# A change to a kernel

A Trainium2 kernel in raw Bass for eight cores. Each change is traced through the code before it is run; then its result is given, and at the end why.

## The reference

~~~python
import jax, jax.numpy as jnp
from jax import lax
import numpy as np
D_MODEL = 1024
BATCH = 8
SEQ = 2048
DEPTH = 2
DEC_BATCH = 128
DEC_SEQ = 4
PAST_LEN = 16384
PAGE_SIZE = 128
N_META = 16
GLA_HEADS = 4
GLA_DK = D_MODEL // 2
GLA_DV = D_MODEL
GLA_DKH = GLA_DK // GLA_HEADS
GLA_DVH = GLA_DV // GLA_HEADS
GATE_RANK = 16
GATE_TAU = 16.0
GLA_CHUNK = 64
POOL_WIDTH = D_MODEL // 2
POOL_WINDOWS = (2, 4, 8, 16)
POOL_GROUPS = len(POOL_WINDOWS)
POOL_GW = POOL_WIDTH // POOL_GROUPS
POOL_BUF = max(POOL_WINDOWS) - 1
N_BRANCH = 2
EPS = 1e-6
IN_SIZES = (GLA_DK, GLA_DK, GLA_DV, GLA_DV, POOL_WIDTH, POOL_WIDTH, GATE_RANK, N_BRANCH * D_MODEL)
IN_OFFSETS = tuple(int(o) for o in np.cumsum(IN_SIZES)[:-1])
IN_COLS = int(sum(IN_SIZES))
kernel_name = "gla_pool_hybrid_step"
def rmsnorm(x, g):
    xf = x.astype(jnp.float32)
    y = xf * lax.rsqrt(jnp.mean(xf * xf, axis=-1, keepdims=True) + EPS)
    return (y * g.astype(jnp.float32)).astype(x.dtype)
def gla_chunk_step(S, chunk):
    q, k, v, la = chunk
    qf = q.astype(jnp.float32)
    kf = k.astype(jnp.float32)
    vf = v.astype(jnp.float32)
    b = jnp.cumsum(la, axis=2)
    C = q.shape[2]
    causal = jnp.tril(jnp.ones((C, C), dtype=bool))
    diff = b[:, :, :, None, :] - b[:, :, None, :, :]
    decay = jnp.exp(jnp.where(causal[None, None, :, :, None], diff, -jnp.inf))
    A = jnp.einsum('bhid,bhjd,bhijd->bhij', qf, kf, decay)
    o = jnp.einsum('bhij,bhjv->bhiv', A, vf) + jnp.einsum('bhid,bhdv->bhiv', qf * jnp.exp(b), S)
    bC = b[:, :, -1:, :]
    kd = kf * jnp.exp(bC - b)
    S_new = jnp.exp(bC[:, :, 0, :])[..., None] * S + jnp.einsum('bhjd,bhjv->bhdv', kd, vf)
    return S_new, o
def gla_scan(q, k, v, la, S0, chunk):
    B, L, H, _ = q.shape
    DV = v.shape[-1]
    n = L // chunk
    def to_chunks(t):
        return t.reshape(B, n, chunk, H, t.shape[-1]).transpose(1, 0, 3, 2, 4)
    S, o = lax.scan(gla_chunk_step, S0.astype(jnp.float32),
                    (to_chunks(q), to_chunks(k), to_chunks(v), to_chunks(la)))
    o = o.transpose(1, 0, 3, 2, 4).reshape(B, L, H, DV)
    return o, S
def pool_mix(u_ext, n_prev, pos0, w_pool, scale):
    B, T, C = u_ext.shape
    L = T - n_prev
    uf = u_ext.astype(jnp.float32)
    cs = jnp.concatenate([jnp.zeros((B, 1, C), jnp.float32), jnp.cumsum(uf, axis=1)], axis=1)
    idx = n_prev + np.arange(L)
    pos = pos0 + np.arange(L)
    hi = cs[:, idx + 1]
    u_new = uf[:, n_prev:]
    outs = []
    for g, w in enumerate(POOL_WINDOWS):
        sl = slice(g * POOL_GW, (g + 1) * POOL_GW)
        lo = cs[:, np.maximum(idx + 1 - w, 0), sl]
        cnt = jnp.asarray(np.minimum(w, pos + 1), jnp.float32)[None, :, None]
        z = (hi[..., sl] - lo) / cnt - u_new[..., sl]
        outs.append(jnp.einsum('blc,cd->bld', z, w_pool[g].astype(jnp.float32)))
    return jnp.concatenate(outs, axis=-1) * scale.astype(jnp.float32)
def run_layer(h, prompt, S0, buf, norm_g, w_in, w_alpha, b_alpha, gla_gain, w_a,
              pool_w, pool_scale, w_b, b_merge, w_out):
    B, L, _ = h.shape
    dt = h.dtype
    xn = rmsnorm(h, norm_g)
    z = xn @ w_in
    q, k, v, ga, u, gb, alow, mg = jnp.split(z, IN_OFFSETS, axis=-1)
    q = q.reshape(B, L, GLA_HEADS, GLA_DKH) * (GLA_DKH ** -0.5)
    k = k.reshape(B, L, GLA_HEADS, GLA_DKH)
    v = v.reshape(B, L, GLA_HEADS, GLA_DVH)
    la = jax.nn.log_sigmoid(alow.astype(jnp.float32) @ w_alpha.astype(jnp.float32)
                            + b_alpha.astype(jnp.float32)) / GATE_TAU
    la = la.reshape(B, L, GLA_HEADS, GLA_DKH)
    if prompt:
        S_meta = jnp.zeros((B, GLA_HEADS, GLA_DKH, GLA_DVH), jnp.float32)
        o_m, S1 = gla_scan(q[:, :N_META], k[:, :N_META], v[:, :N_META], la[:, :N_META], S_meta, N_META)
        o_r, S_new = gla_scan(q[:, N_META:], k[:, N_META:], v[:, N_META:], la[:, N_META:], S1, GLA_CHUNK)
        o = jnp.concatenate([o_m, o_r], axis=1)
        y_pool = pool_mix(u, 0, 0, pool_w, pool_scale)
        buf_new = u[:, -POOL_BUF:]
    else:
        o, S_new = gla_scan(q, k, v, la, S0, L)
        u_ext = jnp.concatenate([buf.astype(u.dtype), u], axis=1)
        y_pool = pool_mix(u_ext, POOL_BUF, PAST_LEN, pool_w, pool_scale)
        buf_new = u_ext[:, -POOL_BUF:]
    o = o * lax.rsqrt(jnp.mean(o * o, axis=-1, keepdims=True) + EPS)
    o = o * gla_gain.astype(jnp.float32).reshape(GLA_HEADS, GLA_DVH)
    o = o.reshape(B, L, GLA_DV) * jax.nn.silu(ga.astype(jnp.float32))
    ya = o.astype(dt) @ w_a
    yb = (y_pool * jax.nn.silu(gb.astype(jnp.float32))).astype(dt) @ w_b
    gates = jax.nn.sigmoid(mg.astype(jnp.float32) + b_merge.astype(jnp.float32))
    s_a, s_b = jnp.split(gates, N_BRANCH, axis=-1)
    merged = (s_a * ya.astype(jnp.float32) + s_b * yb.astype(jnp.float32)).astype(dt)
    return h + merged @ w_out, S_new, buf_new
def setup_inputs(seed: int = 0) -> dict:
    key = jax.random.key(seed)
    ks = jax.random.split(key, 18)
    f32 = jnp.float32
    nrm = lambda k, s, sc: jax.random.normal(k, s, f32) * sc
    return {
        "x_prompt": nrm(ks[0], (BATCH, SEQ, D_MODEL), 1.0),
        "x_sample": nrm(ks[1], (DEC_BATCH, DEC_SEQ, D_MODEL), 1.0),
        "state_gla": nrm(ks[2], (DEPTH, DEC_BATCH, GLA_HEADS, GLA_DKH, GLA_DVH), 1.0),
        "state_pool": nrm(ks[3], (DEPTH, DEC_BATCH, POOL_BUF, POOL_WIDTH), 1.0),
        "meta_tokens": nrm(ks[4], (N_META, D_MODEL), 1.0),
        "norm_g": 1.0 + nrm(ks[5], (DEPTH, D_MODEL), 0.02),
        "w_in": nrm(ks[6], (DEPTH, D_MODEL, IN_COLS), D_MODEL ** -0.5),
        "w_alpha": nrm(ks[7], (DEPTH, GATE_RANK, GLA_DK), GATE_RANK ** -0.5),
        "b_alpha": 2.0 + nrm(ks[8], (DEPTH, GLA_DK), 0.5),
        "gla_gain": 1.0 + nrm(ks[9], (DEPTH, GLA_DV), 0.02),
        "w_a": nrm(ks[10], (DEPTH, GLA_DV, D_MODEL), GLA_DV ** -0.5),
        "pool_w": nrm(ks[11], (DEPTH, POOL_GROUPS, POOL_GW, POOL_GW), POOL_GW ** -0.5),
        "pool_scale": 1.0 + nrm(ks[12], (DEPTH, POOL_WIDTH), 0.02),
        "w_b": nrm(ks[13], (DEPTH, POOL_WIDTH, D_MODEL), POOL_WIDTH ** -0.5),
        "b_merge": nrm(ks[14], (DEPTH, N_BRANCH * D_MODEL), 0.02),
        "w_out": nrm(ks[15], (DEPTH, D_MODEL, D_MODEL), D_MODEL ** -0.5),
        "final_norm_g": 1.0 + nrm(ks[16], (D_MODEL,), 0.02),
    }
def reference(x_prompt, x_sample, state_gla, state_pool, meta_tokens, norm_g, w_in, w_alpha,
              b_alpha, gla_gain, w_a, pool_w, pool_scale, w_b, b_merge, w_out, final_norm_g):
    B = x_prompt.shape[0]
    meta = jnp.broadcast_to(meta_tokens[None].astype(x_prompt.dtype), (B, N_META, D_MODEL))
    hp = jnp.concatenate([meta, x_prompt], axis=1)
    hs = x_sample
    sg_p, sp_p, sg_s, sp_s = [], [], [], []
    for l in range(DEPTH):
        lw = (norm_g[l], w_in[l], w_alpha[l], b_alpha[l], gla_gain[l], w_a[l],
              pool_w[l], pool_scale[l], w_b[l], b_merge[l], w_out[l])
        hp, S_p, buf_p = run_layer(hp, True, None, None, *lw)
        hs, S_s, buf_s = run_layer(hs, False, state_gla[l], state_pool[l], *lw)
        sg_p.append(S_p)
        sp_p.append(buf_p)
        sg_s.append(S_s)
        sp_s.append(buf_s)
    y_prompt = rmsnorm(hp[:, N_META:], final_norm_g)
    y_sample = rmsnorm(hs, final_norm_g)
    return (y_prompt, y_sample, jnp.stack(sg_p), jnp.stack(sp_p), jnp.stack(sg_s), jnp.stack(sp_s))
~~~

## The kernel

This version passes the check below. Parts that the changes do not touch are left out, as marked.

~~~python
import contextlib
import numpy as np
import concourse.bass as bass
import concourse.mybir as mybir
from concourse.bass_utils import run_bass_kernel_spmd
F32 = mybir.dt.float32
BF16 = mybir.dt.bfloat16
AF = mybir.ActivationFunctionType
ALU = mybir.AluOpType
D = 1024
NL = 2
SEQ = 2048
# ... lines 13 to 15 left out
NS = NSS * TS
NMETA = 16
NM = NS + NMETA
NT = SEQ // 128 + 1
T = NM + SEQ
EPS = 1e-6
WIN = (2, 4, 8, 16)
C_Q, C_K, C_V, C_GA, C_U, C_GB, C_AL, C_MG = 0, 512, 1024, 2048, 3072, 3584, 4096, 4112
CHT = ((0, 1, 2, 3), (4, 5, 6), (7, 8, 9), (10, 11, 12), (13, 14, 15, 16))
NCH = len(CHT)
def t_off(t):
    return 0 if t == 0 else NM + (t - 1) * 128
def t_len(t):
    return NM if t == 0 else 128
# ... lines 30 to 40 stand in the diff
CF_CAUS = 128
CF_MASKM = 256
CF_INVCNT = CF_MASKM + NM
CF_ROWMASK = CF_INVCNT + 64
CF_SPLIT = CF_ROWMASK + 17
# ... lines 46 to 52 stand in the diff
    ENGS = ("pe", "act", "dve", "pool", "sp")
    debug_tags = False
    def __init__(self):
        self.ops = []
# ... lines 57 to 74 left out
    def add(self, eng, fn, r=(), w=(), dma=False, after=(), cost=300.0, lat=150.0, attach=False, tset=None):
# ... lines 76 to 116 left out
        self.ops.append(dict(eng=eng, fn=fn, deps=deps, dma=dma, token=None, cost=float(cost), lat=float(lat),
                             tag=tag, dk=dk if self.debug_tags else None, ctx=getattr(self, "ctx", None),
                             attach=attach, tset=tset))
        return i
    def list_schedule(self):
# ... lines 122 to 126 left out
        for i, op in enumerate(ops):
            for d, kind in op["deps"].items():
# ... lines 129 to 131 left out
                succ[d].append((i, soft))
                npred[i] += 1
        ready_t = [0.0] * n
        done_t = [0.0] * n
        start_t = [0.0] * n
        engs = list(self.ENGS)
# ... lines 138 to 144 stand in the diff
                heapq.heappush(pend[ops[i]["eng"]], (0.0, i))
        nsched = 0
        order = []
        last_on = {}
        while nsched < n:
            best = None
            for e in engs:
                T = free_t[e]
                while pend[e] and pend[e][0][0] <= T:
                    heapq.heappush(avail[e], heapq.heappop(pend[e])[1])
                if avail[e]:
                    st_, idx = T, avail[e][0]
                elif pend[e]:
                    st_, idx = pend[e][0]
# ... lines 159 to 162 left out
            st_, idx, e = best
# ... lines 164 to 169 left out
            if self.debug_tags:
                cd = None
                for d_ in op["deps"]:
                    if cd is None or done_t[d_] > done_t[cd]:
                        cd = d_
                op["st"] = st_
                op["crit"] = cd if (cd is not None and done_t[cd] >= st_ - 1e-6) else ("eng", last_on.get(e))
                last_on[e] = idx
# ... lines 178 to 186 stand in the diff
                    cur_set[0] = op["tset"]
                    cst += 1280.0
                free_t[e] = st_ + cst
                done_t[idx] = st_ + cst + op["lat"]
            order.append(idx)
            nsched += 1
            for j, soft in succ[idx]:
# ... lines 194 to 254 left out
    def emit(self, nc):
        self.finalize()
        ops = self.ops
        with contextlib.ExitStack() as st:
            sems = {}
            for e in self.ENGS:
                sems[("eng", e)] = st.enter_context(nc.semaphore("s_" + e))
            for k in range(N_SP_SEMS):
                sems[("dma", "sp", k)] = st.enter_context(nc.semaphore("dsp_%d" % k))
            for k in range(N_POOL_SEMS):
                sems[("dma", "pool", k)] = st.enter_context(nc.semaphore("dpl_%d" % k))
            block = st.enter_context(nc.Block())
            def run_engine(ename, eng):
                seen = {}
                for op in ops:
# ... lines 270 to 285 left out
                    if op["token"] is not None:
                        sk, val = op["token"]
                        inst.then_inc(sems[sk], 16 if op["dma"] else 1)
# ... lines 289 to 294 left out
            def _(e):
                run_engine("pe", e)
            @block.scalar
            def _(e):
                run_engine("act", e)
            @block.vector
            def _(e):
                run_engine("dve", e)
            @block.gpsimd
            def _(e):
                run_engine("pool", e)
            @block.sync
            def _(e):
                run_engine("sp", e)
def make_consts():
# ... lines 310 to 321 left out
    inv = np.zeros((4, NMETA), np.float32)
    for g, w in enumerate(WIN):
        for p in range(NMETA):
            inv[g, p] = 1.0 / min(w, p + 1)
# ... lines 326 to 332 stand in the diff
    nc = bass.Bass("TRN2", target_bir_lowering=False)
    def din(name, shape, dt=F32):
        return nc.dram_tensor(name, list(shape), dt, kind="ExternalInput").ap()
    def dout(name, shape, dt=F32):
        return nc.dram_tensor(name, list(shape), dt, kind="ExternalOutput").ap()
    xp = din("xp", [SEQ, D])
# ... lines 339 to 356 left out
    with contextlib.ExitStack() as st:
        def sb(name, shape, dt):
            return st.enter_context(nc.sbuf_tensor("sb_" + name, list(shape), dt))
        XN = sb("XN", [128, 8 * T], BF16)
        OT = sb("OT", [128, 8 * T], BF16)
        YP = sb("YP", [128, 4 * T], BF16)
        MB = sb("MB", [128, 4 * T], F32)
        RG = sb("RG", [128, RING * 512], BF16)
        class Region:
# ... lines 366 to 368 left out
            def take(self, n, dt=F32, at=None):
                nb = n * (4 if dt == F32 else 2)
                o = self.pos if at is None else at
                end = (o + nb + 255) // 256 * 256
                assert end <= self.size, (self.name, end)
                self.pos = end
                ap = self.t[:, o // 4:(o + nb) // 4]
                if dt != F32:
                    ap = ap.bitcast(dt)
                return ap, ["%s%d" % (self.name, g) for g in range(o // 256, end // 256)]
        X = Region("X", 25600)
        Y = Region("Y", 20480)
        ident_f = sb("ident_f", [128, 128], F32)
        ident_bf = sb("ident_bf", [128, 128], BF16)
        mask = sb("mask", [128, 128], BF16)
        maskm = sb("maskm", [128, NM], BF16)
        rm0 = sb("rm0", [128, C_LEN[0]], BF16)
# ... lines 386 to 396 stand in the diff
        rst = sb("rst", [128, 24], F32)
        ebc = sb("ebc", [128, 8], F32)
        ebcm = sb("ebcm", [128, 34], F32)
        gst = sb("gst", [128, 24], F32)
# ... lines 401 to 411 stand in the diff
        on, on_k = X.take(1024, BF16)
# ... lines 413 to 428 stand in the diff
        ob_pos = [0] * NCH
        def ob(c, n, name, dt=F32):
            o = 8 * C_OFF[c] + 2 * C_LEN[c] + ob_pos[c]
            nb = 2 * n if dt == F32 else n
            ob_pos[c] += (nb + 15) // 16 * 16
            assert ob_pos[c] <= 6 * C_LEN[c]
            ap = OT[:, o:o + nb]
# ... lines 436 to 445 left out
        am, am_k = sA[:, 0:NSS * 19], sA_k
        bm, bm_k = sB[:, 0:NSS * 19], sB_k
        sptok, sptok_k = ob(3, 1024, "sptok")
        zT = [ob(4, 512, "zT%d" % i, BF16) for i in range(2)]
# ... lines 450 to 463 stand in the diff
        hbx = {t: X.take(1024, at=(t - 4) * 4096) for t in range(4, 8)}
        banks = [st.enter_context(nc.psum_tensor("bank%d" % i, [128, 512], F32)) for i in range(8)]
        for i in range(8):
            S.exclusive.add("B%d" % i)
        bpos = {"P": 0, "G": 0}
        pools = {"P": (0, 1, 2, 3), "G": (4, 5, 6, 7)}
        def bank(p):
            ids = pools[p]
            i = ids[bpos[p] % len(ids)]
            bpos[p] += 1
            S.bank_gen[i] = S.bank_gen.get(i, 0) + 1
            return banks[i], "B%d@%d" % (i, S.bank_gen[i])
        def bfv(b):
            return b[:, 0:512].bitcast(BF16)
# ... lines 478 to 482 left out
        def mm(out, lhsT, rhs, start, stop, r, w, sgc=False):
            N = fsz(rhs)
            c = max(N, 128 if N > 8 else 64) / 2.4 + 3.0
            if lhsT.dtype == F32:
                c *= 4.0
            return S.add("pe", lambda e: e.matmul(out, lhsT=lhsT, rhs=rhs, start=start, stop=stop,
                                                  skip_group_check=sgc), r=r, w=w, cost=c, lat=300.0, attach=True)
        def tr(out, in_, ident, r, w):
            c = 58.0 if in_.dtype != F32 else 200.0
            return S.add("pe", lambda e: e.transpose(out, in_, ident), r=r, w=w, cost=c, lat=300.0, attach=True)
        def act(out, in_, func, r, w, bias=None, scale=None, accum_out=None):
# ... lines 494 to 506 left out
        def ecost(eng, n_, f=1.0):
# ... lines 508 to 510 left out
        def tt(eng, out, in0, in1, op, r, w, cost=None):
            return S.add(eng, lambda e: e.tensor_tensor(out=out, in0=in0, in1=in1, op=op), r=r, w=w,
                         cost=cost or ecost(eng, fsz(out)), lat=150.0)
        def ts(eng, out, in0, s1, r, w, s2=None, op0=ALU.mult, op1=None):
            c = ecost(eng, fsz(out), 0.62)
            if op1 is None:
                return S.add(eng, lambda e: e.tensor_scalar(out=out, in0=in0, scalar1=s1, scalar2=None, op0=op0),
                             r=r, w=w, cost=c, lat=150.0)
            return S.add(eng, lambda e: e.tensor_scalar(out=out, in0=in0, scalar1=s1, scalar2=s2, op0=op0, op1=op1),
                         r=r, w=w, cost=c, lat=150.0)
        def stt(out, in0, scalar, in1, op0, op1, r, w):
            return S.add("dve", lambda e: e.scalar_tensor_tensor(out=out, in0=in0, scalar=scalar, in1=in1, op0=op0,
                                                                 op1=op1), r=r, w=w, cost=ecost("dve", fsz(out)),
                         lat=150.0)
        def cp(eng, out, in_, r, w):
            if eng == "act":
                return act(out, in_, AF.Copy, r, w)
            return S.add(eng, lambda e: e.tensor_copy(out=out, in_=in_), r=r, w=w,
                         cost=ecost(eng, fsz(out), 0.7 if eng == "dve" else 1.0), lat=150.0)
        def memset(eng, ap, val, w, r=()):
            return S.add(eng, lambda e: e.memset(ap, val), r=r, w=w, cost=ecost(eng, fsz(ap)))
        def dma(out, in_, r, w, eng="sp", after=(), **kw):
            nb = 1
            for d_ in list(out.shape):
                nb *= int(d_)
# ... lines 536 to 545 stand in the diff
        def xn_tile(t, kc):
            c = CHUNK_OF[t]
            o = 8 * C_OFF[c] + kc * C_LEN[c] + t_off(t) - C_OFF[c]
            return XN[:, o:o + t_len(t)]
        def xn_keys(c):
            return ["xn%d" % t for t in CHT[c]]
# ... lines 552 to 554 left out
        def b_keys(c, h):
            return ["mb%d_%d" % (c, 2 * h), "mb%d_%d" % (c, 2 * h + 1)]
# ... lines 557 to 568 left out
        wdma = []
        def wload(l, src, width, at, cells=0, after=()):
            n_ = max(cells, (width + 511) // 512)
            assert at + n_ <= RING
            ks = ["R%d" % i for i in range(at, at + n_)]
            ap = RG[:, at * 512:(at + n_) * 512]
            wdma.append(dma(ap[:, 0:width], wpk[l][:, src:src + width], r=[], w=ks, eng="pool", after=after,
                            max_dma_last_dim=4096))
            return ap, ks
        def proj(dst, wcell, wk, c, bk, kcs=8, w0=0, m=128):
# ... lines 579 to 586 stand in the diff
        memset("dve", rmp[:, :], 1.0, w=["rm"])
        memset("dve", rmp[:, :].rearrange("p (a b) -> p a b", b=128)[:, :, 0:1], 0.0, w=["rm"], r=["rm"])
        memset("dve", rm0[:, :], 1.0, w=["rm"])
        memset("dve", rm0[:, 0:NS].rearrange("p (a b) -> p a b", b=TS)[:, :, 0:1], 0.0, w=["rm"], r=["rm"])
        memset("dve", rm0[:, NS:NS + 1], 0.0, w=["rm"], r=["rm"])
        memset("dve", rm0[:, NM:C_LEN[0]].rearrange("p (a b) -> p a b", b=128)[:, :, 0:1], 0.0, w=["rm"], r=["rm"])
        def consts():
# ... lines 594 to 600 stand in the diff
        def build_wst(l, eng):
            ks = ["ob_sA", "ob_sB", "ob_uw0", "ob_uw1"]
            wf = uw[0][0][:, 0:512]
            rr = uw[1][0][:, 0:512]
            wb0 = sA[:, 0:256].bitcast(BF16)
            wb1 = sB[:, 0:256].bitcast(BF16)
            dma(wf, wal8[l], r=[], w=ks)
# ... lines 608 to 613 left out
            tt(eng, wst[:, :], wst[:, :], wb1, ALU.add, r=ks + ["wst"], w=["wst"])
            ts(eng, wb1, rr, splitm[:, 2:3], r=ks + ["inv"], w=ks, s2=1.0, op1=ALU.mult)
            tt(eng, wst[:, :], wst[:, :], wb1, ALU.add, r=ks + ["wst"], w=["wst"])
        cnt = {"hb": 0, "xs": 0, "unit": 0, "z": 0, "S": 0, "B": 0, "mrg": 0, "sin": 0}
        def rsqrt_small(buf, key, src, dst, n, cols_n, scale):
            ts("pool", buf[0:n, dst:dst + cols_n], buf[0:n, src:src + cols_n], scale, r=[key], w=[key], s2=EPS,
               op0=ALU.mult, op1=ALU.add)
# ... lines 621 to 627 stand in the diff
            if l < 0 and t in hbx:
                h_ap, hk = hbx[t]
            else:
                h_ap, hk = hb[cnt["hb"] % 4]
                cnt["hb"] += 1
            half = [hk[0:8], hk[8:16]]
            hm = ["hbm"] if t == 0 and l <= 0 else []
            if l <= 0:
                if t == 0:
                    S.alias(["hbm"], hk)
# ... lines 638 to 645 stand in the diff
                to = t_off(t) - C_OFF[c]
                for b in range(2):
                    b_, bk_ = bank("P")
                    for kc in range(8):
                        mm(b_[0:n, 0:512], m_blk(c, kc)[:, to:to + n],
                           wo[kc // 2][0][:, (kc % 2) * 1024 + b * 512:(kc % 2) * 1024 + (b + 1) * 512], kc == 0,
                           kc == 7, r=wo[kc // 2][1] + ["mb%d_%d" % (c, kc)], w=[bk_])
# ... lines 653 to 665 left out
            if l < NL - 1:
# ... lines 667 to 671 left out
                bt, btk = bank("G")
                btb = bfv(bt)
# ... lines 674 to 676 left out
                N = C_LEN[c]
                to = t_off(t) - C_OFF[c]
                gc = (l + 1) * 40 + CL_G
                dst = XN[:, 8 * C_OFF[c]:8 * C_OFF[c] + 8 * N].rearrange("p (k m) -> p k m", m=N)[:, :, to:to + n]
                tt("dve", dst, V(btb, 8, n), cols[:, gc:gc + 8].unsqueeze(2).to_broadcast([128, 8, n]), ALU.mult,
                   r=[btk, "cols"], w=["xn%d" % t])
            else:
                stt(h_ap[0:n, :], h_ap[0:n, :], rs, fgf[0:n, :], ALU.mult, ALU.mult, r=hk + [sk] + fgf_k, w=hk)
                if t == 0:
# ... lines 686 to 707 stand in the diff
            act(MB[:, o:o + 4 * N], MB[:, o:o + 4 * N], AF.Ln, r=allk, w=allk, bias=1.0, scale=1.0)
            rm = rm0 if c == 0 else rmp
# ... lines 710 to 716 stand in the diff
        def pool_unit(l, c, g, wb, wpw):
            N = C_LEN[c]
            i = cnt["B"] % 2
# ... lines 720 to 801 left out
        def att_unit(l, h, c, wqk, wv, wga):
            N = C_LEN[c]
            u = cnt["unit"]
            cnt["unit"] += 1
            p = u % 2
            ts_ = [t for t in CHT[c] if t > 0]
            nt = len(ts_)
# ... lines 809 to 815 stand in the diff
            hp = h % 2
            em, emk = ebcm[:, 17 * hp:17 * hp + 17], "ebcm%d" % hp
            act(e_ap[:, 0:nt].unsqueeze(2), V(bb[:, base:N], nt, 128)[:, :, 127:128], AF.Exp, r=bk, w=[ek],
                scale=-1.0 / 16.0)
            if c == 0:
                act(em[:, 0:16].unsqueeze(2), bb[:, 0:NS].rearrange("p (s t) -> p s t", t=TS)[:, :, TS - 1:TS],
                    AF.Exp, r=bk, w=[emk], scale=-1.0 / 16.0)
# ... lines 823 to 834 left out
            if c == 0:
                tt("pool", kdT[:, 0:NS].rearrange("p (s t) -> p s t", t=TS),
                   k_ap[:, 0:NS].rearrange("p (s t) -> p s t", t=TS),
                   em[:, 0:16].unsqueeze(2).to_broadcast([128, NSS, TS]), ALU.mult, r=kk + [emk], w=kdT_k)
                tt("pool", kdT[:, NS:NM], k_ap[:, NS:NM], em[:, 16:17].to_broadcast([128, NMETA]), ALU.mult,
                   r=kk + [emk], w=kdT_k)
                cp("pool", q0, q_ap[:, 0:NS], r=qk, w=q0_k)
            def vproj(dst, t, bk_):
                for kc in range(8):
# ... lines 844 to 860 stand in the diff
                mm(bA[0:NM, 0:NM], k_ap[:, 0:NM], q_ap[:, 0:NM], True, True, r=kk + qk, w=[bAk])
            for j in range(nt):
                s_ = slice(base + j * 128, base + (j + 1) * 128)
                mm(bA[:, s_], k_ap[:, s_], q_ap[:, s_], True, True, r=kk + qk, w=[bAk])
            tt("dve", V(ATm, nt, 128), V(bA[:, base:N], nt, 128), mask[:, :].unsqueeze(1).to_broadcast([128, nt, 128]),
# ... lines 866 to 868 left out
            bt, btk = bank("G")
            btb = bfv(bt)
# ... lines 871 to 887 left out
            for d in range(2):
# ... lines 889 to 895 left out
                if c == 0:
                    cp("pool", z0[:, d * NM:(d + 1) * NM], z_ap[:, 0:NM], r=zk, w=z0_k)
                yield
            for j0 in range(0, nt, 2):
                pr = list(range(j0, min(j0 + 2, nt)))
                bo, bok = bank("G")
# ... lines 902 to 908 stand in the diff
                for jj, j in enumerate(pr):
# ... lines 910 to 916 stand in the diff
                    cnt["S"] += 1
                    sn_ap, snk = Sst[cnt["S"] % 3]
                    mm(o_, ATm[:, j * 128:(j + 1) * 128], vv, True, False, r=ATm_k + vkk, w=[bok])
                    mm(o_, q_ap[:, s_], sb_ap, False, True, r=qk + sbk, w=[bok])
                    stt(sn_ap, so_ap, e_ap[:, j:j + 1], bp[:, jj * 256:(jj + 1) * 256], ALU.mult, ALU.add,
# ... lines 922 to 992 left out
        def merge_unit(l, cb, c, wc):
            N = C_LEN[c]
# ... lines 995 to 1018 left out
        def run(g):
            for _ in g:
                pass
        def weave(*streams):
            tot = [float(sum(w_ for _, w_ in s_)) or 1.0 for s_ in streams]
            done = [0.0] * len(streams)
            cur = [list(s_) for s_ in streams]
            sub = [0.0] * len(streams)
            while any(cur):
                q = min((i for i in range(len(streams)) if cur[i]), key=lambda i: (done[i] + sub[i]) / tot[i])
                g, w_ = cur[q][0]
                try:
                    next(g)
                    sub[q] = min(sub[q] + w_ / 8.0, w_ * 0.99)
                except StopIteration:
# ... lines 1034 to 1056 stand in the diff
            return [(merge_unit(l, LAST + i, c, w_), 5.0) for i, w_ in enumerate(ws)]
        wo = None
        for l in range(NL):
            def b_(*cg):
# ... lines 1061 to 1103 stand in the diff
                wpw = wload(l, WP_PW, 512, 4)
# ... lines 1105 to 1112 stand in the diff
                weave(a_(3), s_(2))
                weave(a_(4), s_(3) + so_())
            if l + 1 < NL:
                build_wst(l + 1, "pool")
            for c in range(NCH):
                S.alias(ot_rest(c), ob_keys[c])
            dma(nsp_s[l, :, 0:11, :], spool[l, :, 4:15, :], r=["ot0_0"], w=[])
            for h in range(1, 4):
                wh = load_h(l, h)
                for c in range(NCH):
                    weave([(att_unit(l, h, c, *wh), 11.0)],
                          [(sample_batch(l, h, c - 1), 2.0)] + ([(sample_out(l, h), 1.0)] if c == 4 else [])
                          if c > 0 else [])
            for cb in range(LAST):
                wc = load_c(l, cb)
                for c in ((1, 2, 3, 4, 0) if cb == 0 else range(NCH)):
# ... lines 1129 to 1135 stand in the diff
        S.emit(nc)
    return nc
def _cols_layout(norm_g, b_alpha, gla_gain, pool_scale, b_merge):
    cols = np.zeros((128, NCOLS), np.float32)
    for l in range(NL):
# ... lines 1141 to 1145 left out
        cols[:, cb + CL_BM:cb + CL_BM + 16] = b_merge[l].reshape(16, 128).T
    return cols
def _pack_weights(w_in, w_a, pool_w, w_b, w_out):
    wp = np.zeros((NL, 128, WP_TOT), np.float32)
    def blk(w, c0, m):
        kc = w.shape[0] // 128
# ... lines 1152 to 1168 stand in the diff
            o = WP_C + c * 3584
            wp[l, :, o:o + 1024] = blk(W, C_MG + c * 128, 128)
            wp[l, :, o + 1024:o + 2048] = blk(W, C_MG + 1024 + c * 128, 128)
            wp[l, :, o + 2048:o + 3072] = blk(w_a[l], c * 128, 128)
            wp[l, :, o + 3072:o + 3584] = blk(w_b[l], c * 128, 128)
        wp[l, :, WP_O:WP_O + 8192] = blk(w_out[l], 0, 1024)
    return wp
def kernel(x_prompt, x_sample, state_gla, state_pool, meta_tokens, norm_g, w_in, w_alpha, b_alpha, gla_gain,
# ... lines 1177 to 1180 left out
    cols = _cols_layout(f(norm_g), f(b_alpha), f(gla_gain), f(pool_scale), f(b_merge))
# ... lines 1182 to 1198 left out
    R = res.results
# ... lines 1200 to 1207 left out
~~~

## The check

Each version is built for the chip and then run in the instruction-level simulator with its race detector on. The run must end, and the outputs must be finite and agree with the reference within bounds. A version can fail by a data race, a semaphore race, a deadlock, NaN or inf, wrong values, a read of memory that it has not written, or a refusal by the build. The simulator fills memory that was never written with NaN and refuses most reads of bytes that still belong to an earlier tile.

## Change 1, to the kernel above

~~~diff
--- before.py
+++ after.py
@@ -30,11 +30,11 @@
 C_OFF = tuple(t_off(ts[0]) for ts in CHT)
 C_LEN = tuple(sum(t_len(t) for t in ts) for ts in CHT)
 CHUNK_OF = {t: c for c, ts in enumerate(CHT) for t in ts}
-WP_AL = 0
-WP_B = 128
+VA = 256 + 16
+WP_B = 0
 WP_PW = WP_B + 8192
 WP_H = WP_PW + 512
-WP_C = WP_H + 4 * 6144
+WP_C = WP_H + 4 * 6144 + 128
 WP_O = WP_C + 8 * 3584
 WP_TOT = WP_O + 8192
 CF_IDENT = 0
@@ -46,7 +46,7 @@
 NCF = CF_SPLIT + 3
 CL_G, CL_BA, CL_GAIN, CL_PS, CL_BM = 0, 8, 12, 20, 24
 NCOLS = 80
-RING = 36
+RING = 35
 N_SP_SEMS = 40
 N_POOL_SEMS = 8
 class Sched:
@@ -138,7 +138,7 @@
         pend = {e: [] for e in engs}
         avail = {e: [] for e in engs}
         free_t = {e: 0.0 for e in engs}
-        dma_free = [0.0]
+        dma_free = {"sp": 0.0, "pool": 0.0}
         cur_set = [0]
         for i in range(n):
             if npred[i] == 0:
@@ -178,9 +178,9 @@
             if op["dma"]:
                 issue = 60.0 if e == "sp" else 900.0
                 free_t[e] = st_ + issue
-                xfer_start = max(st_ + issue, dma_free[0])
-                dma_free[0] = xfer_start + op["cost"]
-                done_t[idx] = xfer_start + op["cost"] + 1800.0
+                xfer_start = max(st_ + issue, dma_free[e])
+                dma_free[e] = xfer_start + op["cost"]
+                done_t[idx] = xfer_start + op["cost"] + (1800.0 if e == "sp" else 4500.0)
             else:
                 cst = op["cost"]
                 if op["tset"] is not None and op["tset"] != cur_set[0]:
@@ -326,7 +326,7 @@
     cf[:, CF_INVCNT:CF_INVCNT + 64] = inv.reshape(1, -1)
     for a in range(NM):
         cf[a, CF_ROWMASK + (a // TS if a < NS else NSS)] = 1.0
-    for blk, m in ((0, 0), (1, 1), (2, 0), (3, 1), (4, 2), (6, 0)):
+    for blk, m in ((0, 0), (1, 1), (2, 2), (4, 0), (5, 1), (6, 0)):
         cf[16 * blk:16 * blk + 16, CF_SPLIT + m] = 1.0
     return cf
 def build_nc():
@@ -386,11 +386,13 @@
         rmp = sb("rmp", [128, 512], BF16)
         invcnt = sb("invcnt", [128, 64 + 20], F32)
         cols = sb("cols", [128, NCOLS], F32)
-        negc = sb("negc", [128, NCOLS], F32)
+        negc = sb("negc", [128, 8], F32)
         halfc = sb("halfc", [128, NCOLS], F32)
         negh = sb("negh", [128, 4], F32)
         wst = sb("wst", [128, 512], BF16)
         ast = sb("ast", [128, 512], BF16)
+        ast_tok = sb("ast_tok", [128, 512], BF16)
+        alr = sb("alr", [128, 64], F32)
         ar1 = sb("ar1", [128, 512], F32)
         zq0 = sb("zq0", [128, 192], F32)
         carry = sb("carry", [128, 60], F32)
@@ -401,11 +403,10 @@
         rowm = invcnt[:, 64:81]
         splitm = invcnt[:, 81:84]
         enb, enb_k = X.take(512)
-        qT, kT, v_tok = [], [], []
+        qT, kT = [], []
         for i in range(2):
             qT.append(X.take(512, BF16))
             kT.append(X.take(512, BF16))
-            v_tok.append(X.take(1024, BF16))
         kdT, kdT_k = X.take(512, BF16)
         kd_tok, kd_tok_k = X.take(512, BF16)
         ATm, ATm_k = X.take(512, BF16)
@@ -413,16 +414,17 @@
         zb = [X.take(512) for _ in range(3)]
         Sst = [X.take(256) for _ in range(3)]
         S_bf = [X.take(256, BF16) for _ in range(2)]
+        v_tok = [X.take(1024, BF16) for _ in range(2)]
         S_in = [Y.take(1024) for _ in range(2)]
         S_bfs, S_bfs_k = Y.take(1024, BF16)
         kdm, kdm_k = Y.take(2048, BF16)
         osT, osT_k = Y.take(128)
         ar1b = ar1[:, :].bitcast(BF16)
         v0, v0_k = ar1b[:, 0:256], ["v0"]
-        on0, on0_k = ar1b[:, 256:512], ["on0"]
-        kd0, kd0_k = ar1b[:, 512:640], ["kd0"]
-        kdmeta, kdmeta_k = ar1b[:, 640:768], ["kdmeta"]
-        AT0, AT0_k = ar1b[:, 768:896], ["AT0"]
+        on0, on0_k = ar1b[:, 272:528], ["on0"]
+        kd0, kd0_k = ar1b[:, 528:656], ["kd0"]
+        kdmeta, kdmeta_k = ar1b[:, 656:784], ["kdmeta"]
+        AT0, AT0_k = ar1b[:, 784:912], ["AT0"]
         z0, z0_k = zq0[:, 0:2 * NM], ["z0"]
         q0, q0_k = zq0[:, 2 * NM:2 * NM + NS // 2].bitcast(BF16), ["q0"]
         ob_keys = {c: [] for c in range(NCH)}
@@ -450,14 +452,7 @@
         utok, utok_k = ob(4, 512, "utok")
         def ot_rest(c):
             return ["ot%d_%d" % (c, h) for h in range(1, 4)] + (["ots_%d" % h for h in range(1, 4)] if c == 0 else [])
-        mrg = []
-        for i in range(2):
-            a = X.take(512, at=2048 + i * 4096)
-            b = X.take(512, at=2048 + i * 4096 + 2048)
-            mrg.append((a, b))
-        a = X.take(512, at=0)
-        b = X.take(512, at=10240)
-        mrg.append((a, b))
+        mrg = [(X.take(512, at=o0), X.take(512, at=o1)) for o0, o1 in ((2048, 4096), (21504, 6144), (0, 13312))]
         Y.pos = 0
         hb = [Y.take(1024) for _ in range(4)]
         xsb = [Y.take(1024, BF16) for _ in range(2)]
@@ -536,10 +531,12 @@
             nb *= 4 if out.dtype == F32 else 2
             if eng == "pool" and in_.dtype != out.dtype:
                 nb *= 2
+            rate = q_rate[eng]
             return S.add(eng, lambda e: e.dma_start(out=out, in_=in_, **kw), r=r, w=w, dma=True, after=after,
-                         cost=nb / 230.0)
+                         cost=nb / rate)
         def V(ap2d, nchunk, n):
             return ap2d[:, 0:nchunk * n].rearrange("p (c m) -> p c m", m=n)
+        q_rate = {"sp": 130.0, "pool": 130.0}
         def xn_rhs(c, kc):
             o = 8 * C_OFF[c] + kc * C_LEN[c]
             return XN[:, o:o + C_LEN[c]]
@@ -579,8 +576,8 @@
             for kc in range(kcs):
                 mm(dst, wcell[:, w0 + kc * m:w0 + (kc + 1) * m], xn_rhs(c, kc), kc == 0, kc == kcs - 1,
                    r=wk + xn_keys(c), w=[bk])
-        cft = RG[:, 29 * 512:31 * 512].bitcast(F32)
-        cft_k = ["R29", "R30"]
+        cft = RG[:, 25 * 512:27 * 512].bitcast(F32)
+        cft_k = ["R25", "R26"]
         dma(cft[:, 0:NCF], cf_d[:, :], r=[], w=cft_k)
         dma(cols[:, :], cols_d[:, :], r=[], w=["cols"])
         memset("dve", negh[:, :], -0.5, w=["negh"])
@@ -594,7 +591,7 @@
             act(halfc[:, :], cols[:, :], AF.Copy, r=["cols"], w=["halfc"], scale=0.5)
             cp("dve", ident_bf[:, :], cft[:, CF_IDENT:CF_IDENT + 128], r=cft_k, w=["ident_bf"])
             cp("dve", invcnt[:, :], cft[:, CF_INVCNT:CF_INVCNT + 84], r=cft_k, w=["inv"])
-            ts("dve", negc[:, :], cols[:, :], -1.0, r=["cols"], w=["negc"])
+            ts("dve", V(negc, 2, 4), V(cols, 2, 40)[:, :, CL_BA:CL_BA + 4], -1.0, r=["cols"], w=["negc"])
             cp("pool", ident_f[:, :], cft[:, CF_IDENT:CF_IDENT + 128], r=cft_k, w=["ident_f"])
             cp("pool", mask[:, :], cft[:, CF_CAUS:CF_CAUS + 128], r=cft_k, w=["mask"])
             cp("pool", maskm[:, :], cft[:, CF_MASKM:CF_MASKM + NM], r=cft_k, w=["maskm"])
@@ -621,7 +618,6 @@
             tt("pool", buf[0:n, dst:dst + cols_n], buf[0:n, dst:dst + cols_n], negh[0:n, 0:cols_n], ALU.pow,
                r=[key, "negh"], w=[key], cost=550.0)
         xdma = {}
-        xafter = {}
         def stage_d(l, t, wo):
             n = t_len(t)
             c = CHUNK_OF[t]
@@ -638,8 +634,7 @@
                     dma(h_ap[0:NS, :], xs[:, :], r=[], w=hk)
                     dma(h_ap[NS:NM, :], meta[:, :], r=[], w=["hbm"])
                 else:
-                    xdma[t] = dma(h_ap[:, :], xp[(t - 1) * 128:t * 128, :], r=[], w=hk,
-                                  after=xafter.get(t, ()) if l < 0 else ())
+                    xdma[t] = dma(h_ap[:, :], xp[(t - 1) * 128:t * 128, :], r=[], w=hk)
             else:
                 dma(h_ap[0:n, :], H1[t_off(t):t_off(t) + n, :], r=["H1_%d" % t], w=hk)
             if l >= 0:
@@ -686,22 +681,51 @@
                     dma(y_s[:, :], h_ap[0:NS, :], r=hk, w=[])
                 else:
                     dma(y_p[(t - 1) * 128:t * 128, :], h_ap[:, :], r=hk, w=[])
-        def alpha(l, c, wal):
+        def v_of(h, c, p):
+            if h > 0:
+                return v_tok[p][0], lambda j, m=1: v_tok[p][1][2 * j:2 * (j + m)]
+            o = 8 * C_OFF[c] + (2 * NM if c == 0 else 0)
+            return OT[:, o:o + 2 * (C_LEN[c] - (NM if c == 0 else 0))], lambda j, m=1: ["ot%d_0" % c]
+        def va_unit(l, c, wv):
             N = C_LEN[c]
-            ba, bak = bank("P")
-            proj(ba[:, 0:N], wal[0], wal[1], c, bak)
-            cp("act", ast[:, 0:N], ba[:, 0:N], r=[bak], w=["ast"])
-            tt("dve", ar1[96:128, 0:N], ba[96:128, 0:N], ast[96:128, 0:N], ALU.subtract, r=[bak, "ast"], w=["ar1"])
-            tt("dve", ast[32:64, 0:N], ba[32:64, 0:N], ast[32:64, 0:N], ALU.subtract, r=[bak, "ast"], w=["ast"])
-            cp("act", ast[96:128, 0:N], ar1[96:128, 0:N], r=["ar1", "ast"], w=["ast"])
-            tt("dve", ast[96:128, 0:N], ar1[96:128, 0:N], ast[96:128, 0:N], ALU.subtract, r=["ar1", "ast"], w=["ast"])
+            v_ap, v_k = v_of(0, c, 0)
+            for j, t in enumerate(CHT[c]):
+                n = t_len(t)
+                bv, bvk = bank("P")
+                for kc in range(8):
+                    mm(bv[0:n, 0:VA], xn_tile(t, kc), wv[0][:, kc * VA:(kc + 1) * VA], kc == 0, kc == 7,
+                       r=wv[1] + ["xn%d" % t], w=[bvk])
+                jj = j - (1 if c == 0 else 0)
+                if t == 0:
+                    cp("act", v0[0:n, :], bv[0:n, 0:256], r=[bvk], w=v0_k)
+                else:
+                    cp("act", v_ap[:, jj * 256:(jj + 1) * 256], bv[0:n, 0:256], r=[bvk], w=v_k(jj))
+                a4 = ast_tok[0:n, 128 * j:128 * j + 128].rearrange("p (b m) -> p b m", m=16)
+                al_ = bv[0:n, 256:VA].unsqueeze(1)
+                r4 = alr[0:n, 16 * j:16 * j + 16].unsqueeze(1)
+                ak = ["att%d" % j]
+                cp("dve", a4[:, 0:4, :], al_.to_broadcast([n, 4, 16]), r=[bvk], w=ak)
+                tt("dve", r4, al_, a4[:, 0:1, :], ALU.subtract, r=[bvk] + ak, w=["alr%d" % j])
+                cp("dve", a4[:, 4:6, :], r4.to_broadcast([n, 2, 16]), r=["alr%d" % j], w=ak)
+                tt("dve", a4[:, 6:8, :], r4.to_broadcast([n, 2, 16]), a4[:, 4:6, :], ALU.subtract,
+                   r=["alr%d" % j] + ak, w=ak)
+                yield
+            bt, btk = bank("G")
+            btb = bfv(bt)
+            o = 0
+            for j, t in enumerate(CHT[c]):
+                n = t_len(t)
+                tr(btb[:, o:o + n], ast_tok[0:n, 128 * j:128 * j + 128], ident_bf[0:n, 0:n],
+                   r=["att%d" % j, "ident_bf"], w=[btk])
+                o += n
+            cp("act", ast[:, 0:N], btb[:, 0:N], r=[btk], w=["ast"])
             yield
             for h in range(4):
                 bl, blk = bank("G")
                 mm(bl[:, 0:N], wst[:, h * 128:(h + 1) * 128], ast[:, 0:N], True, True, r=["wst", "ast"],
                    w=[blk])
                 act(b_ap(c, h), bl[:, 0:N], AF.Exp, r=[blk, "negc"], w=b_keys(c, h),
-                    bias=negc[:, l * 40 + CL_BA + h:l * 40 + CL_BA + h + 1], scale=-1.0)
+                    bias=negc[:, 4 * l + h:4 * l + h + 1], scale=-1.0)
             yield
             o = 4 * C_OFF[c]
             allk = m_keys(c)
@@ -710,7 +734,7 @@
             for h in range(4):
                 S.add("dve", lambda e, h=h: e.tensor_tensor_scan(out=b_ap(c, h), data0=rm[:, 0:N], data1=b_ap(c, h),
                                                                  initial=0.0, op0=ALU.mult, op1=ALU.add),
-                      r=["rm"] + b_keys(c, h), w=b_keys(c, h), cost=80.0 + 2.15 * N, lat=150.0)
+                      r=["rm"] + b_keys(c, h), w=b_keys(c, h), cost=80.0 + 2.8 * N, lat=150.0)
         def pool_pre(l):
             dma(sptok[0:120, :].rearrange("p (r c) -> p r c", r=2),
                 spool[l].rearrange("(r s) p c -> (s p) r c", r=2), r=[], w=sptok_k)
@@ -809,7 +833,7 @@
             base = NM if c == 0 else 0
             q_ap, qk = qT[p]
             k_ap, kk = kT[p]
-            v_ap, vk = v_tok[p]
+            v_ap, v_k = v_of(h, c, p)
             ek, bk = "ebc%d" % p, b_keys(c, h)
             e_ap = ebc[:, 4 * p:4 * p + 4]
             bb = b_ap(c, h)
@@ -844,17 +868,17 @@
                     mm(dst, xn_tile(t, kc), wv[0][:, kc * 256:(kc + 1) * 256], kc == 0, kc == 7,
                        r=wv[1] + ["xn%d" % t], w=[bk_])
             yield
-            if c == 0:
+            if c == 0 and h > 0:
                 bv, bvk = bank("P")
                 vproj(bv[0:NM, 0:256], 0, bvk)
                 cp("act", v0[0:NM, :], bv[0:NM, 0:256], r=[bvk], w=v0_k)
-            for j in range(0, nt, 2):
+            for j in range(0, nt, 2) if h > 0 else ():
                 pr = ts_[j:j + 2]
                 bv, bvk = bank("P")
                 for jj, t in enumerate(pr):
                     vproj(bv[:, jj * 256:(jj + 1) * 256], t, bvk)
                 m = len(pr)
-                cp("act", v_ap[:, j * 256:(j + m) * 256], bv[:, 0:m * 256], r=[bvk], w=vk[4 * (j // 2):4 * (j // 2) + 4])
+                cp("act", v_ap[:, j * 256:(j + m) * 256], bv[:, 0:m * 256], r=[bvk], w=v_k(j, m))
                 yield
             bA, bAk = bank("G")
             if c == 0:
@@ -902,7 +926,7 @@
                 bp, bpk = bank("G")
                 for jj, j in enumerate(pr):
                     vv = v_ap[:, j * 256:(j + 1) * 256]
-                    vkk = vk[4 * (j // 2):4 * (j // 2) + 4]
+                    vkk = v_k(j)
                     mm(bp[:, jj * 256:(jj + 1) * 256], kd_tok[:, j * 128:(j + 1) * 128], vv, True, True,
                        r=kd_tok_k + vkk, w=[bpk])
                 o_list = []
@@ -910,7 +934,7 @@
                     t = ts_[j]
                     s_ = slice(base + j * 128, base + (j + 1) * 128)
                     vv = v_ap[:, j * 256:(j + 1) * 256]
-                    vkk = vk[4 * (j // 2):4 * (j // 2) + 4]
+                    vkk = v_k(j)
                     o_ = bo[:, jj * 256:(jj + 1) * 256]
                     so_ap, sok = Sst[cnt["S"] % 3]
                     sb_ap, sbk = S_bf[cnt["S"] % 2]
@@ -1034,23 +1058,20 @@
                     cur[q].pop(0)
                     done[q] += w_
                     sub[q] = 0.0
-        def load_al(l):
-            ap, ks = wload(l, WP_AL, 128, 33, cells=3)
-            o = ap[:, 0:128].rearrange("p (k m) -> p k m", m=16).unsqueeze(2).to_broadcast([128, 8, 8, 16])
-            dst = ap[:, 128:128 + 1024].rearrange("p (k r m) -> p k r m", r=8, m=16)
-            cp("dve", dst, o, r=ks, w=ks)
-            return ap[:, 128:1152], ks
         WB_AT = (0, 5, 9, 13)
-        WC_AT = (0, 7, 14, 21, 14, 29, 0, 7)
-        WH_AT = ((17, 21, 25), (29, 0, 4), (8, 12, 16), (20, 24, 28))
+        WC_AT = (0, 7, 28, 21, 14, 28, 0, 7)
+        WH_AT = ((17, 30, 21), (25, 29, 0), (4, 8, 12), (16, 20, 24))
         LAST = 6
         def load_b(l, g, after=()):
             return wload(l, WP_B + g * 2048, 2048, WB_AT[g], after=after)
         def load_c(l, cb):
             return wload(l, WP_C + cb * 3584, 3584, WC_AT[cb])
-        def load_h(l, h, after=()):
-            o = WP_H + h * 6144
-            return [wload(l, o + 2048 * i, 2048, WH_AT[h][i], after=after) for i in range(3)]
+        def load_h(l, h, part=None):
+            o = WP_H + h * 6144 + (128 if h else 0)
+            if part is not None:
+                w_ = 8 * VA if h == 0 and part == 1 else 2048
+                return wload(l, o + 2048 * part + (128 if h == 0 and part == 2 else 0), w_, WH_AT[h][part])
+            return [load_h(l, h, i) for i in range(3)]
         def d_tiles(l, c, wo):
             return [(stage_d(l, t, wo), 7.0 if l >= 0 else 1.0) for t in CHT[c]]
         def m_units(l, c, ws):
@@ -1061,43 +1082,46 @@
                 return [(pool_unit(l, c, g, wb[g], wpw), 3.0) for c, g in cg]
             def a_(c):
                 return [(att_unit(l, 0, c, *wh), 11.0)]
-            def al_(c):
-                return [(alpha(l, c, wal), 2.5)]
+            def va_(c):
+                return [(va_unit(l, c, wh[1]), 7.0)]
             def s_(*js):
                 return [(sample_batch(l, 0, j), 2.0) for j in js]
             def so_():
                 return [(sample_out(l, 0), 1.0)]
             if l == 0:
-                wal = load_al(0)
+                wh = [None] * 3
+                wh[1] = load_h(0, 0, 1)
                 wb = [load_b(0, 0)]
                 consts()
-                for t in CHT[0][0:3]:
+                va0 = va_unit(0, 0, wh[1])
+                for t in CHT[0]:
                     run(stage_d(-1, t, None))
+                    next(va0)
                 build_wst(0, "dve")
-                run(stage_d(-1, 3, None))
                 pool_pre(0)
-                wb.append(load_b(0, 1, after=[xdma[2]]))
-                wpw = wload(0, WP_PW, 512, 4, after=[xdma[2]])
-                xafter.update({4: [wdma[1]], 5: [wdma[1]], 6: [wdma[1]], 7: [wdma[2]], 8: [wdma[2]], 9: [wdma[2]]})
-                weave(al_(0) + b_((0, 0), (0, 1)), d_tiles(-1, 1, None))
-                wb.append(load_b(0, 2, after=[xdma[6]]))
-                weave(al_(1) + b_((1, 0), (1, 1), (0, 2), (1, 2)), d_tiles(-1, 2, None))
-                wb.append(load_b(0, 3, after=[xdma[8]]))
-                xafter.update({10: [wdma[5]], 11: [wdma[5]]})
-                weave(al_(2) + b_((2, 0), (2, 1), (2, 2), (0, 3), (1, 3), (2, 3)), d_tiles(-1, 3, None))
-                wh = load_h(0, 0, after=[xdma[12]])
-                weave(al_(3) + b_((3, 0), (3, 1), (3, 2), (3, 3)), d_tiles(-1, 4, None), a_(0))
-                weave(al_(4) + b_((4, 0), (4, 1), (4, 2), (4, 3)), a_(1))
+                wb.append(load_b(0, 1))
+                wpw = wload(0, WP_PW, 512, 4)
+                wh[0] = load_h(0, 0, 0)
+                weave([(va0, 3.0)] + b_((0, 0), (0, 1)), d_tiles(-1, 1, None))
+                wb.append(load_b(0, 2))
+                wh[2] = load_h(0, 0, 2)
+                wb.append(load_b(0, 3))
+                weave(va_(1) + b_((1, 0), (1, 1), (0, 2), (1, 2)), d_tiles(-1, 2, None))
+                weave(va_(2) + b_((2, 0), (2, 1), (2, 2), (0, 3), (1, 3), (2, 3)), d_tiles(-1, 3, None))
+                weave(va_(3) + b_((3, 0), (3, 1), (3, 2), (3, 3)), d_tiles(-1, 4, None), a_(0))
+                q_rate.update(sp=230.0, pool=280.0)
+                weave(va_(4) + b_((4, 0), (4, 1), (4, 2), (4, 3)), a_(1))
                 weave(a_(2), s_(0, 1))
                 weave(a_(3), s_(2))
                 weave(a_(4), s_(3) + so_())
             else:
                 wl = [load_c(l - 1, cb) for cb in range(LAST, 8)]
-                wo = [wload(l - 1, WP_O + i * 2048, 2048, 17 + 4 * i) for i in range(4)]
-                wal = load_al(l)
+                wo = [wload(l - 1, WP_O + i * 2048, 2048, 14 + 4 * i) for i in range(4)]
+                wh = [None] * 3
+                wh[1] = load_h(l, 0, 1)
                 weave(m_units(l - 1, 0, wl))
                 for c in range(1, NCH):
-                    weave(m_units(l - 1, c, wl), d_tiles(l - 1, c - 1, wo), al_(c - 2) if c > 1 else [])
+                    weave(m_units(l - 1, c, wl), d_tiles(l - 1, c - 1, wo), va_(c - 2) if c > 1 else [])
                 for c in range(NCH):
                     S.alias(ob_keys[c], ot_rest(c))
                 wb = [load_b(l, 0)]
@@ -1105,8 +1129,9 @@
                 wb += [load_b(l, g) for g in range(1, 4)]
                 pool_pre(l)
                 c4 = [(c, g) for c in (0, 1) for g in range(4)]
-                weave(d_tiles(l - 1, 4, wo) + al_(3) + al_(4), b_(*c4))
-                wh = load_h(l, 0)
+                weave(d_tiles(l - 1, 4, wo) + va_(3) + va_(4), b_(*c4))
+                wh[0] = load_h(l, 0, 0)
+                wh[2] = load_h(l, 0, 2)
                 weave(b_((2, 0), (2, 1), (2, 2), (2, 3)), a_(0))
                 weave(b_((3, 0), (3, 1), (3, 2), (3, 3)), a_(1), s_(0))
                 weave(b_((4, 0), (4, 1), (4, 2), (4, 3)), a_(2), s_(1))
@@ -1129,7 +1154,7 @@
                     run(merge_unit(l, cb, c, wc))
         l = NL - 1
         wl = [load_c(l, cb) for cb in range(LAST, 8)]
-        wo = [wload(l, WP_O + i * 2048, 2048, 17 + 4 * i) for i in range(4)]
+        wo = [wload(l, WP_O + i * 2048, 2048, 14 + 4 * i) for i in range(4)]
         dma(fgf, fg_d[:, :], r=[], w=fgf_k)
         for c in range(NCH + 1):
             weave(m_units(l, c, wl) if c < NCH else [], d_tiles(l, c - 1, wo) if c > 0 else [])
@@ -1152,17 +1177,20 @@
         return w[:, c0:c0 + m].reshape(kc, 128, m).transpose(1, 0, 2).reshape(128, kc * m)
     for l in range(NL):
         W = w_in[l]
-        wp[l, :, WP_AL:WP_AL + 128] = W[:, C_AL:C_AL + 16].reshape(8, 128, 16).transpose(1, 0, 2).reshape(128, 128)
         for g in range(4):
             o = WP_B + g * 2048
             wp[l, :, o:o + 1024] = blk(W, C_U + g * 128, 128)
             wp[l, :, o + 1024:o + 2048] = blk(W, C_GB + g * 128, 128)
         wp[l, :, WP_PW:WP_PW + 512] = pool_w[l].transpose(1, 0, 2).reshape(128, 512)
         for h in range(4):
-            o = WP_H + h * 6144
+            o = WP_H + h * 6144 + (128 if h else 0)
             wp[l, :, o:o + 1024] = blk(W, C_Q + h * 128, 128)
             wp[l, :, o + 1024:o + 2048] = blk(W, C_K + h * 128, 128)
-            wp[l, :, o + 2048:o + 4096] = blk(W, C_V + h * 256, 256)
+            wv = W[:, C_V + h * 256:C_V + (h + 1) * 256]
+            if h == 0:
+                wv = np.concatenate([wv, W[:, C_AL:C_AL + 16]], axis=1)
+                o += 128
+            wp[l, :, WP_H + h * 6144 + (128 if h else 0) + 2048:o + 4096] = blk(wv, 0, wv.shape[1])
             wp[l, :, o + 4096:o + 5120] = blk(W, C_GA + h * 256, 128)
             wp[l, :, o + 5120:o + 6144] = blk(W, C_GA + h * 256 + 128, 128)
         for c in range(8):
~~~

### Trace

**Step 1. Hunks in order.**
- Pack constants: `VA = 272`, `WP_AL` goes, `WP_B = 0`, and `WP_C` moves by 128.
- `RING` goes from 36 to 35 cells of 512 bf16.
- Scheduler model: DMA time is kept per queue, with different latencies.
- `CF_SPLIT` masks: blocks 0,4,6 / 1,5 / 2.
- SBUF: `negc` shrinks to 8 columns; `ast_tok` and `alr` are new.
- Region X: `v_tok` moves to the end. The `ar1b` slices shift, and `mrg` gets new offsets.
- `dma` cost uses `q_rate`; `cft` moves to cells 25-26; `negc` is computed compactly; `xafter` goes.
- `alpha` becomes `va_unit`, which makes head 0's v (into OT) and the alpha split token-major.
- `att_unit` takes v through `v_of` and skips its v projection for h = 0.
- `load_al` goes; `WC_AT`, `WH_AT` and `load_h` change.
- The layer 0 and layer 1 sequences change; `wo` moves from cell 17+4i to 14+4i, twice.
- The host pack puts the 16 alpha columns beside head 0's v.

**Step 2. Does the pack match the loads?** For h = 0, q and k take WP_H+0..2047. The v block runs from WP_H+2048 to `o + 4096` with o = WP_H+128, which is 2176 columns = 8*272. ga starts at WP_H+4224. `load_h` reads part 1 at +2048 with width 2176, and part 2 at 4096+128. For h = 1 both sides start at WP_H+6144+128. h = 3 ends at WP_H+24576+128 = WP_C. The two sides agree.

**Step 3. Do X and ar1 fit?** enb 2048, q/k 4096, kdT, kd_tok and ATm 3072, on 2048: 11264. zb adds 6144 (17408), Sst 3072 (20480), S_bf 1024 (21504), v_tok 4096: 25600, exactly `Region("X", 25600)`. The `mrg` takes end at 23552 at most. In `ar1b`, AT0 ends at 912 of 1024. SBUF tensors change by +1024 (ast_tok) +256 (alr) -288 (negc) -1024 (ring) = -32 bytes per partition. There is no growth.

**Step 4. Is the new alpha split right?** `a4[:, 0:4]` holds bf16(al) and r4 = al - bf16(al). Blocks 4:6 hold bf16(r4), and 6:8 hold the remainder. Masks pair weight part 0 with blocks 0, 4 and 6, part 1 with 1 and 5, and part 2 with 2. Those are hi·w0, hi·w1, hi·w2, mid·w0, mid·w1 and low·w0, the wanted terms. Blocks 3 and 7 meet zero mask rows. Each vector op has one PSUM input at most (`al_`), and writes go to SBUF. The bias index `4*l + h` fits `V(negc, 2, 4)` filled from columns 12..15 and 52..55. The transpose puts bf16 into a bf16 view, with chunk 0 length 80+3*128 = 464 and chunk 4 length 512. 272 fp32 columns fit in one bank of 512.

**Step 5. Is everything written before va0 goes on?** `consts()` writes `ident_bf` and `negc` before the generator's transposes. For chunk 0 the four `next(va0)` calls cover the four tiles. `build_wst` comes before the fifth step. The order holds.

**Step 6. Does v in OT survive until it is read?** v for head 0 sits in the first 2*C_LEN elements of the chunk, under key `ot%d_0`. The `ob` buffers start after `2 * C_LEN[c]`, so they are disjoint. Head 0's output goes to the same area. Whether it is written after the last pair's matmuls depends on lines left out; `on` holds a whole chunk of 1024, which permits it. This point stays open.

**Step 7. Ring cells, layer 0.** wh[1] takes 5 cells, 30..34, and 30+5 = 35 satisfies the assert. wb takes 0-3, 5-8, 9-12 and 13-16; wpw takes 4; wh[0] 17-20; wh[2] 21-24; cft 25-26. All are disjoint. `load_h(l,1)` takes 25-28, 29-32 and 0-3 after head 0 is traced. h=2 takes 4-15 and h=3 takes 16-27. `WC_AT` blocks of 7 cells end at 34 at most. These reuses follow their last traced readers.

**Step 8. Ring cells, layer 1 entry.** The live loads are:
- wl at 0-6 and 7-13.
- `wo = [wload(l - 1, WP_O + i * 2048, 2048, 14 + 4 * i)...]`: wo[0] 14-17, wo[1] 18-21, wo[2] 22-25, wo[3] 26-29.
- wh[1] 30-34.

These are disjoint at load time. The loop for c = 1..4 traces `d_tiles(l - 1, c - 1, wo)`, that is chunks 0..3. Chunk 4 is still to come.

Then `wb = [load_b(l, 0)]` writes cells 0-3, wpw cell 4, and `wb += [load_b(l, g) for g in range(1, 4)]` writes 5-8, 9-12 and, from `WB_AT = (0, 5, 9, 13)`, 13-16. Only after that comes `weave(d_tiles(l - 1, 4, wo) + va_(3) + va_(4), b_(*c4))`.

Does g = 3 hit a live block? Its 2048 elements fill cells 13, 14, 15 and 16. wo[0] occupies 14, 15, 16 and 17 and is still needed by chunk 4. Before the change wo began at 17, just above cell 16; the new base of 14 removes that gap.

**Step 9. Follow the overlap.** In `stage_d`, kc = 0 reads `wo[0][0][:, 0:1024]` (cells 14-15), and kc = 1 reads columns 1024..2047 (cells 16-17). Tiles 13, 14, 15 and 16 are traced after the wb[3] load. The reads name keys R14..R17, the same keys that load writes. The dependency is therefore read-after-write on the new contents: ordered, with no race, but the wrong bytes. All of the kc = 0 block and the b = 0 half of kc = 1 hold u/gb projection weights of layer 1 instead of `w_out` of layer 0. The bytes are written and finite. No printed generation check guards ring keys; the one shown, `bank_gen`, is for PSUM banks.

**Step 10. Size of the effect.** merged @ w_out for tiles 13..16 gets one whole K-block of eight wrong, and half the output columns of another, with weights of similar size (1024^-0.5). The hidden state of the last 512 tokens is off by a sizeable fraction of the layer's contribution. It reaches y_prompt, the layer 1 state S and the pool tail. That is far above rounding.

**Step 11. The final layer.** There wo at 14-29 meets wl at 0-13 and no wb load follows, so this use is sound.

**Step 12. Weighing.** The overwrite of wo[0] follows from trace order and holds on every schedule. The open point of step 6 would also give finite wrong values, since its keys order the accesses. Nothing found suggests a refusal, a deadlock or NaN. The forecast is a run that ends with finite outputs that disagree with the reference, first through tiles 13..16 of layer 0's output projection.

Verdict before the run: it gives wrong values (chance of passing: 3 in 100).

### Result

The version gave wrong values.

~~~text
output 0 (8, 2048, 1024): relative error 1.357e-01 (under 2e-2 is asked for); farthest at (4, 1949, 146): -0.7544562816619873 for 0.8579791188240051
output 1 (128, 4, 1024): relative error 3.896e-03 (under 2e-2 is asked for); farthest at (82, 2, 471): -0.14482572674751282 for -0.12189645320177078
output 2 (2, 8, 4, 128, 256): relative error 2.205e-01 (under 2e-2 is asked for); farthest at (1, 7, 3, 85, 28): -17.24429702758789 for -0.9019127488136292
output 3 (2, 8, 15, 512): relative error 1.729e-01 (under 2e-2 is asked for); farthest at (1, 5, 12, 175): -0.9499266147613525 for 0.13041362166404724
output 4 (2, 128, 4, 128, 256): relative error 5.063e-03 (under 2e-2 is asked for); farthest at (1, 7, 2, 41, 80): -9.783771514892578 for -9.921405792236328
output 5 (2, 128, 15, 512): relative error 1.770e-03 (under 2e-2 is asked for); farthest at (1, 57, 13, 493): 0.5090603828430176 for 0.5278553366661072
~~~

## Trying a fix

Step 9 found this fault. `wb[3]` fills ring cells 13-16 before chunk 4 reads `wo[0]` in 14-17. Output 0's farthest element, row 1949, lies in tile 16; outputs 2 and 3 also fail, 4 and 5 pass. A repair must load `wb[3]` after chunk 4's `stage_d`; growing the ring needs more SBUF.

~~~diff
--- before.py
+++ after.py
@@ -1127,8 +1127,10 @@
                 wb = [load_b(l, 0)]
                 wpw = wload(l, WP_PW, 512, 4)
-                wb += [load_b(l, g) for g in range(1, 4)]
+                wb += [load_b(l, g) for g in range(1, 3)]
                 pool_pre(l)
-                c4 = [(c, g) for c in (0, 1) for g in range(4)]
+                c4 = [(c, g) for c in (0, 1) for g in range(3)]
                 weave(d_tiles(l - 1, 4, wo) + va_(3) + va_(4), b_(*c4))
+                wb.append(load_b(l, 3))
+                weave(b_((0, 3), (1, 3)))
                 wh[0] = load_h(l, 0, 0)
                 wh[2] = load_h(l, 0, 2)
~~~

During chunk 4's output projection the ring then holds wb[0..2] and wpw in cells 0-12, wo in 14-29 and wh[1] in 30-34, all disjoint. Group 3 still runs chunks 0 and 1 before chunk 2. The new risks are a changed interleaving of bank generations and left-out lines of `pool_unit` that might depend on group order; layer 0 already traces group 3 late. Step 6's open point could still surface, but the small sample errors make that unlikely. Chance of passing: 90 in 100.

The patched version passed the check.

The pass confirms that holding group 3 back cures the overwrite; the patched version was not run on a chip. It gives up tracing two `pool_unit`s beside chunk 4's `stage_d`. "must load `wb[3]` after" holds only with `WB_AT` kept. The forecast's "small sample errors" say nothing of step 6, since `if t == 0:` sends sample v to `v0`, not to OT.

## Why change 1 failed

A ring cell may be reloaded only after its last reader is traced, because a read takes whatever the latest traced load of its cells put there. That rule comes from the kernel's hand-placed cells and the order of its `wload` calls. Before the change the base `17 + 4 * i` kept `wo` just above the last `wb` cell, so the early load was harmless. A chip would be harmed too, since the program itself asks for the wrong bytes.

The trace in hindsight. The forecast was right, by the true cause; steps 8 and 9 decided it, and step 10's reach into y_prompt, layer 1's state and the pool tail matches the outputs that failed. Three details are false, and none of them bears on the verdict. Step 4 takes the `negc` columns as 12..15 and 52..55, but `CL_BA` is 8, so they are columns 8..11 and 48..51, which are the ones the bias needs. Step 1 says that `WP_C` moves by 128: its distance from `WP_H` grows by 128, but `WP_B` falls by 128, so `WP_C` itself stays at 33408. Step 9 says that the load writes the same keys R14..R17: it writes R13..R16, so R14 to R16 are the shared ones. Step 6 rested on left-out lines and stayed open. The patched version keeps the same `v_of` and passes, which settles v in OT for the simulator, and likewise the split, the pack and the other ring cells.

To carry over. When a hand-placed weight ring is shrunk or a base moved, list each load's cells against every block whose readers are traced later, since shared keys can order a wrong overwrite without any race report.
